# A change to a kernel

A Trainium2 kernel in Tile for eight cores. Each change is traced through the code before it is run; then its result is given, and at the end why.

## The reference

~~~python
import jax
import jax.numpy as jnp
from jax import lax
import numpy as np
D_MODEL = 1024
BATCH = 1
SEQ = 512
DEPTH = 1
CHUNK = 64
EPS = 1e-6
NEG_INF = -1e30
CONV_CH = 512
CONV_K = 31
N_Q_HEADS = 8
N_KV_HEADS = 2
HEAD_DIM = 64
Q_GROUP = N_Q_HEADS // N_KV_HEADS
ATTN_WIDTH = N_Q_HEADS * HEAD_DIM
KV_WIDTH = N_KV_HEADS * HEAD_DIM
WINDOW = 128
WINDOW_CHUNKS = WINDOW // CHUNK
BAND = WINDOW_CHUNKS * CHUNK
N_BRANCH = 2
OFF_CONV = 0
OFF_Q = OFF_CONV + 2 * CONV_CH
OFF_K = OFF_Q + ATTN_WIDTH
OFF_V = OFF_K + KV_WIDTH
OFF_GATE = OFF_V + KV_WIDTH
IN_COLS = OFF_GATE + N_BRANCH * D_MODEL
PEER_HEADS = 8
PEER_NKEYS = 128
PEER_N = PEER_NKEYS * PEER_NKEYS
PEER_QDIM = 256
PEER_HALF = PEER_QDIM // 2
PEER_TOPK = 16
PEER_BLOCK = 128
N_MOD = 6
kernel_name = "hybrid_conv_swa_peer_block"
def rms_norm(x, g):
    x32 = x.astype(jnp.float32)
    y = x32 * lax.rsqrt(jnp.mean(x32 * x32, axis=-1, keepdims=True) + EPS)
    return (y * g.astype(jnp.float32)).astype(x.dtype)
def layer_norm(x, g, b):
    x32 = x.astype(jnp.float32)
    mu = jnp.mean(x32, axis=-1, keepdims=True)
    var = jnp.mean(jnp.square(x32 - mu), axis=-1, keepdims=True)
    y = (x32 - mu) * lax.rsqrt(var + EPS)
    return (y * g.astype(jnp.float32) + b.astype(jnp.float32)).astype(x.dtype)
def alibi_slopes(n):
    return jnp.asarray(2.0 ** (-8.0 * np.arange(1, n + 1) / n), dtype=jnp.float32)
def conformer_conv(a, w_dw, b_dw, ln_g, ln_b, w_pw):
    u = a[..., :CONV_CH] * jax.nn.sigmoid(a[..., CONV_CH:])
    y = lax.conv_general_dilated(
        u, w_dw[:, None, :].astype(u.dtype), window_strides=(1,),
        padding=[(CONV_K - 1, 0)],
        dimension_numbers=("NWC", "WIO", "NWC"), feature_group_count=CONV_CH)
    y = layer_norm(y + b_dw, ln_g, ln_b)
    return jax.nn.silu(y) @ w_pw
def _band(t):
    n_chunks = t.shape[1]
    tp = jnp.pad(t, ((0, 0), (WINDOW_CHUNKS - 1, 0), (0, 0), (0, 0), (0, 0)))
    return jnp.concatenate([tp[:, w:w + n_chunks] for w in range(WINDOW_CHUNKS)], axis=2)
def window_attention(q, k, v, sinks):
    b, s, _ = q.shape
    n_chunks = s // CHUNK
    q = q.reshape(b, n_chunks, CHUNK, N_KV_HEADS, Q_GROUP, HEAD_DIM) * (HEAD_DIM ** -0.5)
    kb = _band(k.reshape(b, n_chunks, CHUNK, N_KV_HEADS, HEAD_DIM))
    vb = _band(v.reshape(b, n_chunks, CHUNK, N_KV_HEADS, HEAD_DIM))
    scores = jnp.einsum("bcqkgd,bcjkd->bkgcqj", q, kb).astype(jnp.float32)
    qi = jnp.arange(CHUNK)[:, None]
    j = jnp.arange(BAND)[None, :]
    dist = jnp.abs(qi + (WINDOW_CHUNKS - 1) * CHUNK - j).astype(jnp.float32)
    valid = (jnp.arange(n_chunks)[:, None] + j // CHUNK - (WINDOW_CHUNKS - 1)) >= 0
    slopes = alibi_slopes(N_Q_HEADS).reshape(N_KV_HEADS, Q_GROUP)
    scores = scores - slopes[:, :, None, None, None] * dist
    scores = jnp.where(valid[:, None, :], scores, NEG_INF)
    sink = sinks.astype(jnp.float32).reshape(N_KV_HEADS, Q_GROUP)[None, :, :, None, None, None]
    m = jnp.maximum(jnp.max(scores, axis=-1, keepdims=True), sink)
    p = jnp.exp(scores - m)
    p = p / (jnp.sum(p, axis=-1, keepdims=True) + jnp.exp(sink - m))
    o = jnp.einsum("bkgcqj,bcjkd->bcqkgd", p.astype(vb.dtype), vb)
    return o.reshape(b, s, ATTN_WIDTH)
def peer(xn, w_pq, sub_keys, u, v):
    b, s, d = xn.shape
    t = b * s
    xf = xn.reshape(t, d)
    q = (xf @ w_pq).reshape(t, PEER_HEADS, 2, PEER_HALF)
    sc = jnp.einsum("thpd,hpnd->thpn", q, sub_keys).astype(jnp.float32)
    vals, idx = lax.top_k(sc, PEER_TOPK)
    cand = (vals[:, :, 0, :, None] + vals[:, :, 1, None, :]).reshape(t, PEER_HEADS, PEER_TOPK * PEER_TOPK)
    cidx = (idx[:, :, 0, :, None] * PEER_NKEYS + idx[:, :, 1, None, :]).reshape(t, PEER_HEADS, PEER_TOPK * PEER_TOPK)
    best, pos = lax.top_k(cand, PEER_TOPK)
    eidx = jnp.take_along_axis(cidx, pos, axis=-1)
    g = jax.nn.softmax(best, axis=-1).astype(xn.dtype)
    n_blk = t // PEER_BLOCK
    eidx = eidx.reshape(n_blk, PEER_BLOCK, PEER_HEADS * PEER_TOPK)
    g = g.reshape(n_blk, PEER_BLOCK, PEER_HEADS * PEER_TOPK)
    xb = xf.reshape(n_blk, PEER_BLOCK, d)
    def block(args):
        xt, it, gt = args
        ue = jnp.take(u, it, axis=0)
        act = jax.nn.gelu(jnp.einsum("td,tkd->tk", xt, ue), approximate=False) * gt
        ve = jnp.take(v, it, axis=0)
        return jnp.einsum("tk,tkd->td", act, ve)
    out = lax.map(block, (xb, eidx, g))
    return out.reshape(b, s, d)
def setup_float32(seed: int = 0) -> dict:
    key = jax.random.key(0)
    ks = jax.random.split(key, 24)
    f32 = jnp.float32
    nrm = lambda k, shape, sc: jax.random.normal(k, shape, f32) * sc
    return {
        "x": nrm(ks[0], (BATCH, SEQ, D_MODEL), 1.0),
        "c": nrm(ks[1], (BATCH, D_MODEL), 1.0),
        "w_ada": nrm(ks[2], (DEPTH, D_MODEL, N_MOD * D_MODEL), D_MODEL ** -0.5),
        "b_ada": nrm(ks[3], (DEPTH, N_MOD * D_MODEL), 0.02),
        "g_norm1": 1.0 + nrm(ks[4], (DEPTH, D_MODEL), 0.02),
        "w_in": nrm(ks[5], (DEPTH, D_MODEL, IN_COLS), D_MODEL ** -0.5),
        "w_dw": nrm(ks[6], (DEPTH, CONV_K, CONV_CH), CONV_K ** -0.5),
        "b_dw": nrm(ks[7], (DEPTH, CONV_CH), 0.02),
        "ln_g": 1.0 + nrm(ks[8], (DEPTH, CONV_CH), 0.02),
        "ln_b": nrm(ks[9], (DEPTH, CONV_CH), 0.02),
        "w_conv_out": nrm(ks[10], (DEPTH, CONV_CH, D_MODEL), CONV_CH ** -0.5),
        "w_attn_out": nrm(ks[11], (DEPTH, ATTN_WIDTH, D_MODEL), ATTN_WIDTH ** -0.5),
        "attn_sinks": nrm(ks[12], (DEPTH, N_Q_HEADS), 0.5),
        "w_out": nrm(ks[13], (DEPTH, D_MODEL, D_MODEL), D_MODEL ** -0.5),
        "g_norm2": 1.0 + nrm(ks[14], (DEPTH, D_MODEL), 0.02),
        "w_pq": nrm(ks[15], (DEPTH, D_MODEL, PEER_HEADS * PEER_QDIM), D_MODEL ** -0.5),
        "sub_keys": nrm(ks[16], (DEPTH, PEER_HEADS, 2, PEER_NKEYS, PEER_HALF), PEER_HALF ** -0.5),
        "peer_u": nrm(ks[17], (DEPTH, PEER_N, D_MODEL), D_MODEL ** -0.5),
        "peer_v": nrm(ks[18], (DEPTH, PEER_N, D_MODEL), PEER_TOPK ** -0.5),
        "g_final": 1.0 + nrm(ks[19], (D_MODEL,), 0.02),
    }
def reference_float32(x, c, w_ada, b_ada, g_norm1, w_in, w_dw, b_dw, ln_g, ln_b, w_conv_out, w_attn_out,
              attn_sinks, w_out, g_norm2, w_pq, sub_keys, peer_u, peer_v, g_final):
    cond = jax.nn.silu(c)
    h = x
    for l in range(DEPTH):
        mod = (cond @ w_ada[l] + b_ada[l])[:, None, :]
        shift1, scale1, gate1, shift2, scale2, gate2 = jnp.split(mod, N_MOD, axis=-1)
        n1 = rms_norm(h, g_norm1[l]) * (1 + scale1) + shift1
        z = n1 @ w_in[l]
        branch_a = conformer_conv(z[..., OFF_CONV:OFF_Q], w_dw[l], b_dw[l], ln_g[l], ln_b[l], w_conv_out[l])
        attn = window_attention(z[..., OFF_Q:OFF_K], z[..., OFF_K:OFF_V], z[..., OFF_V:OFF_GATE], attn_sinks[l])
        branch_b = attn @ w_attn_out[l]
        gates = jax.nn.sigmoid(z[..., OFF_GATE:])
        merged = gates[..., :D_MODEL] * branch_a + gates[..., D_MODEL:] * branch_b
        h = h + gate1 * (merged @ w_out[l])
        n2 = rms_norm(h, g_norm2[l]) * (1 + scale2) + shift2
        h = h + gate2 * peer(n2, w_pq[l], sub_keys[l], peer_u[l], peer_v[l])
    return rms_norm(h, g_final)
_drawn_inputs = setup_float32
def setup_float32(seed=0):
    import zlib
    import numpy as np
    out = dict(_drawn_inputs(seed))
    spreads = {}
    factors = {'b_ada': 2.745,
     'g_norm1': 5.462,
     'b_dw': 6.081,
     'ln_g': 27.589,
     'ln_b': 27.118,
     'attn_sinks': 8.0,
     'g_norm2': 16.569,
     'g_final': 7.839}
    for name, (base, spread) in spreads.items():
        noise = np.random.default_rng([zlib.crc32(name.encode()), seed]).standard_normal(out[name].shape)
        drawn = base * np.exp(spread * noise) if base else spread * noise
        out[name] = jnp.asarray(drawn.astype(out[name].dtype))
    for name, factor in factors.items():
        out[name] = (out[name] * factor).astype(out[name].dtype)
    return out
def setup_inputs():
    return {k: jnp.asarray(v).astype(jnp.bfloat16) for k, v in setup_float32(0).items()}
def reference(**inputs):
    out = reference_float32(**{k: v.astype(jnp.float32) for k, v in inputs.items()})
    return jax.tree.map(lambda v: v.astype(jnp.bfloat16), out)
~~~

## The kernel

This version passes the check below. Parts that the changes do not touch are left out, as marked.

~~~python
import numpy as np
import concourse.bass as bass
from concourse import mybir
BF = mybir.dt.bfloat16
F32 = mybir.dt.float32
I32 = mybir.dt.int32
ALU = mybir.AluOpType
ACT = mybir.ActivationFunctionType
AX = mybir.AxisListType
GROUPS = [list(range(8))]
CORES = ("core_a", "core_b", "hbm")
EPS = 1e-6
def input_shard_spec():
    return {
        "w_dw": (None, None, CORES),
        "b_dw": (None, CORES),
        "attn_sinks": (None, CORES),
        "w_pq": (None, None, CORES),
        "peer_u": (None, CORES, None),
        "peer_v": (None, CORES, None),
    }
def _core_table():
    q = np.arange(64)[:, None]
    j = np.arange(128)[None, :]
    dist = np.abs(q + 64 - j).astype(np.float32)
    out = np.zeros((8, 128, 256), np.float32)
    for h in range(8):
        b = -(2.0 ** (-(h + 1))) * dist
        first = b.copy()
        first[:, :64] = -1e30
        out[h, :64, 0:128], out[h, 64:, 0:128] = first, b
        out[h, :64, 128:256], out[h, 64:, 128:256] = b, b
    return out
def _parity_table():
    out = np.zeros((8, 128, 3), np.float32)
    for h in range(8):
        out[h, :, h % 2] = 1.0
    out[:, :64, 2], out[:, 64:, 2] = 1.0, 0.5
    return out
def kernel(tc, ins, outs):
    nc = tc.nc
    pid = nc.partition_id()
    V, S, T, P, SY = nc.vector, nc.scalar, nc.tensor, nc.gpsimd, nc.sync
# ... lines 44 to 46 left out
    with ExitStack() as st:
        sb = st.enter_context(tc.sbuf_pool(name="sb", bufs=1))
        ps = st.enter_context(tc.psum_pool(name="ps", bufs=1))
        cur = [sb]
        def tl(shape, dt, name, tag=None, bufs=None, pool=None):
            kw = {}
            if tag:
                kw["tag"] = tag
            if bufs:
                kw["bufs"] = bufs
            return (pool or cur[0]).tile(shape, dt, name=name, **kw)
        def mmt(name, shape=(128, 512), dt=F32):
            return ps.tile(list(shape), dt, name=name, tag="mm", bufs=2)
        def hht(name, shape=(128, 512), dt=F32):
            return ps.tile(list(shape), dt, name=name, tag="hh", bufs=3)
        def trt(name, shape=(128, 1024), dt=BF):
            return ps.tile(list(shape), dt, name=name, tag="tr", bufs=2)
        def smt(name, shape, dt=F32):
            return ps.tile(list(shape), dt, name=name, tag="sm", bufs=1)
        def bc(ap, shape):
            return ap.broadcast_to(shape)
        def rsqrt(name, xx, shape, steps=2, fill=lambda: None):
            yy = tl(shape, I32, name + "_y", tag="rq_y" + str(shape[1]))
            V.tensor_scalar(yy[:], xx.bitcast(I32), -0.5, float(0x5F3759DF), ALU.mult, ALU.add)
            yf = yy[:].bitcast(F32)
            uu = tl(shape, F32, name + "_u", tag="rq_u" + str(shape[1]))
            for _ in range(steps):
                fill()
                V.scalar_tensor_tensor(uu[:], yf, -0.5, yf, ALU.mult, ALU.mult)
                fill()
                V.tensor_tensor(uu[:], uu[:], xx, ALU.mult)
                fill()
                V.scalar_tensor_tensor(yf, uu[:], 1.5, yf, ALU.add, ALU.mult)
            return yf
        def after(inst, *befores):
            for b in befores:
                tc.add_manual_dep(inst.ins, b.ins.name,
                                  mybir.DependencyInfo(mybir.DependencyClass.Sync, mybir.DependencyReason.DATA),
                                  reason="load order")
            return inst
        bulk = []
        def load(out, in_, depth=4):
            d = SY.dma_start(out=out, in_=in_)
            if len(bulk) >= depth:
                after(d, bulk[-depth])
            bulk.append(d)
            return d
        def exchange(dst, src, pat, kind):
            with tc.collective(replica_groups=GROUPS, shared_outs=[dst], sems=1) as cc:
                inc = cc.remote_dma_broadcast_einops(dst, src, remote_sem=cc.sems[0], **{kind: pat})
                cc.wait_inc(cc.sems[0], inc, acquire=[dst])
        def alltoall(dst, src):
            exchange(dst, src, "R p S f -> S p R f", "rearrange")
        def allgather(dst, src):
            return exchange(dst, src, "R p f -> S p R f", "repeat")
        wco = tl([128, 2, 4, 1024], BF, "wco", tag="L0")
        wout = tl([128, 8, 1024], BF, "wout", tag="L1")
        ust = [tl([128, 8, 1024], BF, "ust%d" % i, tag="L%d" % (2 + i)) for i in range(2)]
        wpq = tl([128, 8, 256], BF, "wpq")
        uT = tl([128, 8, 2048], BF, "uT")
        n2a = tl([128, 8, 8, 64], BF, "n2a")
        vca = tl([128, 14], F32, "vca")
        vec = tl([128, 24], F32, "vec")
        lnv = tl([128, 9], F32, "lnv")
        mod1 = tl([128, 8, 2], F32, "mod1")
        mod2 = tl([128, 8, 4], F32, "mod2")
        G2 = tl([128, 8], F32, "G2")
        ga1h = tl([128, 8], F32, "ga1h")
        xoT = tl([128, 8, 64], F32, "xoT")
        kT16 = tl([128, 16, 128], BF, "kT16")
        ryy = tl([128, 8, 64], BF, "ryy")
        ryo = tl([128, 8, 64], BF, "ryo")
        rg = tl([128, 8, 128], BF, "rg")
        tab = tl([128, 256], F32, "tab")
        ptab = tl([128, 3], F32, "ptab")
        iota8 = tl([128, 128, 8], BF, "iota8")
        ident = tl([128, 128], BF, "ident")
        on512 = tl([128, 128], BF, "on512")
        on1024 = tl([128, 128], BF, "on1024")
        eps1 = tl([1, 128], BF, "eps1")
        ones1 = tl([1, 128], BF, "ones1")
        iota_i = tl([128, 128], I32, "iota_i")
        iota_b = tl([128, 128], BF, "iota_b")
        iota16 = tl([128, 16, 16], BF, "iota16")
        SEG = [(0, 1, 16), (1, 1, 8), (2, 2, 5), (4, 4, 3), (8, 8, 1)]
        NS = sum(n * m for _, n, m in SEG)
        pos_i = tl([128, NS], I32, "pos_i")
        early = tc.sbuf_pool(name="early", bufs=1)
        cur[0] = early.__enter__()
        manual = st.enter_context(ExitStack())
        ET = mybir.EngineType
        manual.enter_context(tc.manual_schedule(engines={ET.PE, ET.Activation, ET.DVE, ET.SP, ET.Pool}))
        ident_f = tl([128, 128], F32, "ident_f")
        P.memset(ident_f[:], 0.0)
# ... lines 141 to 176 left out
        SY.dma_start(out=rowc[:], in_=ins["c"][0].rearrange("(k p) -> k p", p=128))
        S.dma_start(out=x[:, 0], in_=xr[:, 0])
        S.activation(warm[:], ones1[:], ACT.Tanh)
        bar = ins["b_ada"][0]
        S.dma_start(out=rowb[0:2], in_=bar[bass.ds(pid * 256, 256)].rearrange("(k p) -> k p", p=128))
        S.dma_start(out=rows[0:8], in_=ins["g_norm1"][0].rearrange("(k p) -> k p", p=128))
# ... lines 183 to 192 left out
        def keep_warm(n):
            for _ in range(n):
                T.matmul(idle[:], ones_b[:], up[:, 0:512], start=True, stop=True)
# ... lines 196 to 212 left out
        def xt_pe(t):
            tpx = tpxs[t] = trt("tpx")
            for k in range(8):
                T.transpose(tpx[:, k * 128:(k + 1) * 128], x[:, t, k * 128:(k + 1) * 128], ident[:])
            S.activation(junk[:], x[:, t], ACT.Square, accum_out=ssq[:, t:t + 1])
        def xt_dve(t):
            V.tensor_copy(xT[:, :, t * 128:(t + 1) * 128], tpxs[t][:].rearrange("p (k c) -> p k c", k=8))
        def modulation(w, n, b0, dst, tag, send=True):
            mps = smt("mod_ps" + tag, (128, n, 2))
            for m in range(n):
                for k in range(8):
                    T.matmul(mps[:, m, :], w[:, k, m * 128:(m + 1) * 128], cc2[:, k, :], start=(k == 0), stop=(k == 7))
            own = tl([128, n], F32, "modo" + tag) if send else dst
            V.tensor_tensor(own[:], mps[:, :, 0], bada[:, b0:b0 + n], ALU.add)
            last = V.tensor_tensor(own[:], own[:], mps[:, :, 1], ALU.add)
            if send:
                allgather(dst, own[:])
            return last
        xt_pe(0)
        xt_dve(0)
        tpg = trt("tp_g", (128, 64))
        T.transpose(tpg[:, 0:2], rowb[0:2], ident[0:2, 0:2])
        V.tensor_copy(vca[:, 8:10], tpg[:, 0:2])
        mod_own = modulation(wada, 2, 0, mod1[:], "1")
        xt_pe(1)
        xt_dve(1)
        tpb = trt("tp_b", (128, 64))
        T.transpose(tpb[:, 0:8], rows[0:8], ident[0:8, 0:8])
        V.tensor_copy(vec[:, 0:8], tpb[:, 0:8])
        keep_warm(2)
# ... lines 243 to 246 left out
        W = ins["w_in"][0].rearrange("(k p) n -> p k n", p=128)
# ... lines 248 to 250 left out
        for i in range(7):
            d0, n, off = pieces[i]
            ld = SY.dma_start(out=win[:, :, d0:d0 + n], in_=W[:, :, bass.ds(off, n)])
            if i == 1:
                after(ld, mod_own)
        rows3 = tl([9, 128], BF, "rows3")
        sink = tl([128, 1], BF, "sink")
        wcr = [ins[n][0].rearrange("(r p) n -> p r n", p=128) for n in ("w_conv_out", "w_attn_out")]
        ur = ins["peer_u"][0].rearrange("(i p) d -> p i d", p=128)
        wor = ins["w_out"][0].rearrange("(k p) n -> p k n", p=128)
        wqr = ins["w_pq"][0].rearrange("(k p) n -> p k n", p=128)
        kr = ins["sub_keys"][0].rearrange("h s (g a) d -> (h s g) a d", a=16)
        wada2 = tl([128, 8, 512], BF, "wada2", tag="e1")
        small = [lambda: SY.dma_start(out=rows3[0:4], in_=ins["ln_g"][0].rearrange("(k p) -> k p", p=128)),
                 lambda: SY.dma_start(out=rows3[4:8], in_=ins["ln_b"][0].rearrange("(k p) -> k p", p=128)),
                 lambda: SY.dma_start(out=rows3[8:9, 0:64], in_=ins["b_dw"][:, :]),
                 lambda: SY.dma_start(out=rows3[8:9, 64:128], in_=ins["b_dw"][:, :]),
                 lambda: SY.dma_start(out=tab[:], in_=table[bass.ds(pid, 1)].rearrange("o p j -> (o p) j")),
                 lambda: SY.dma_start(out=sink[:], in_=ins["attn_sinks"][:, :].broadcast_to([128, 1])),
                 lambda: SY.dma_start(out=rowb[2:6], in_=bar[bass.ds(pid * 512 + 2048, 512)].rearrange("(k p) -> k p", p=128)),
                 lambda: SY.dma_start(out=rows[8:16], in_=ins["g_norm2"][0].rearrange("(k p) -> k p", p=128)),
                 lambda: SY.dma_start(out=rows[16:24], in_=ins["g_final"].rearrange("(k p) -> k p", p=128))]
        def next_small():
            if small:
                small.pop(0)()
        for i in range(4):
            load(wada2[:, 2 * i:2 * i + 2], wr[:, 2 * i:2 * i + 2, bass.ds(pid * 512 + 2048, 512)])
            next_small()
        for a in range(2):
            for i in range(4):
                load(wco[:, a, i], wcr[a][:, i])
                next_small()
        mv1 = mod1[:].rearrange("p r m -> p (r m)")
# ... lines 284 to 294 left out
        ms = tl([128, 4], F32, "ms")
        filler = [lambda k=k: V.tensor_scalar(wg[:, k, 128:256], win[:, k, 128:256], G1[:, k:k + 1], None, ALU.mult) for k in range(8)]
        tpw = trt("tp_w", (128, 64))
        T.transpose(tpw[:, 32:48], rows2[:], ident[0:16, 0:16])
        keep_warm(2)
        par = [ptab[:, 0:1], ptab[:, 1:2]]
# ... lines 301 to 303 left out
        dwm = tl([128, 16, 128], BF, "dwm")
        filler[2:2] = [lambda: V.tensor_scalar(wd[:], tpw[:, 32:48], 0.5, None, ALU.mult),
                       lambda: V.tensor_scalar(idp[:, 0], id2[:], par[0], None, ALU.mult),
                       lambda: V.tensor_scalar(idp[:, 1], id2[:], par[1], None, ALU.mult)]
        def dwm_v(r):
            for i in r:
                V.tensor_scalar(dwm[:, i], idpf, wd[:, i:i + 1], None, ALU.mult)
        def fill():
            if filler:
                filler.pop(0)()
        def scale_s(o0, ks):
            for k in ks:
                S.activation(wg[:, k, o0:o0 + 128], win[:, k, o0:o0 + 128], ACT.Copy, scale=G1[:, k:k + 1])
# ... lines 317 to 344 left out
        MB = [(0, 128), (128, 128), (256, 128), (384, 128), (512, 64)]
        bps = {}
        def zmm(m, z=None, ks=range(8), w=None, first=True, last=True):
            o0, n = MB[m]
            z = z or mmt("z%d" % m)
            for k in ks:
                T.matmul(z[:n], wg[:, k, o0:o0 + n] if w is None else w[:, k], xT[:, k, :],
                         start=(k == 0 and first), stop=(k == 7 and last))
            return z
        def zsum(m):
            o0, n = MB[m]
            b = bps[m] = smt("bz%d" % m, (128, 2))
            for k in range(8):
                T.matmul(b[:n], win[:, k, o0:o0 + n], S1[:, k], start=(k == 0), stop=(k == 7))
        def zbias(m):
            n, b = MB[m][1], bps[m]
            sc = {0: 1.0, 4: 1.0, 1: ptab[:, 2:3], 2: 0.5, 3: 0.5}[m]
            V.tensor_scalar(bz[:n, m:m + 1], b[:n, 0:1], b[:n, 1:2], sc, ALU.add, ALU.mult)
# ... lines 363 to 385 left out
        def taps(r):
            for i in r:
                T.matmul(yp[:], dwm[:, i, :], up[:, 2 * i:2 * i + 512], start=(i == 0), stop=(i == 15))
# ... lines 389 to 421 left out
        def exps(r):
            for i in r:
                S.activation(s[:, i], s[:, i], ACT.Exp, bias=nm[:, i:i + 1], accum_out=den[:, i:i + 1])
# ... lines 425 to 432 left out
        misc = [tl([128, 512], F32, "misc%d" % i, tag=t) for i, t in enumerate(("b5", "zcs", "b4"))]
        def ut(n=1, eng="s"):
            for _ in range(n):
                i = ut.i
                ut.i += 1
                tpu = hht("tpu", (128, 1024), BF)
                for k in range(8):
                    T.transpose(tpu[:, k * 128:(k + 1) * 128], ust[i // 8][:, i % 8, k * 128:(k + 1) * 128], ident[:])
                def evac(i=i, tpu=tpu):
                    (S.copy if eng == "s" else V.tensor_copy)(uT[:, :, i * 128:(i + 1) * 128], tpu[:].rearrange("p (k e) -> p k e", k=8))
                if eng == "d":
                    later.append(evac)
                else:
                    evac()
        ut.i = 0
        later = []
        def meansq(name, src, on, n, w=64):
            p = smt(name, (128, w))
            for r in range(n):
                T.matmul(p[:], on[:], src[:, r], start=(r == 0), stop=False)
            T.matmul(p[:], eps1[:], ones1[:, 0:w], start=False, stop=True)
            return p
        sg = tl([128, 8, 2, 64], BF, "sg")
        def gate_mult(g):
            V.tensor_tensor(misc[1 + g][:], zg[g][:], rb[:], ALU.mult)
        def gate_tanh(g):
            return S.activation(sg[:, :, g, :], misc[1 + g][:].rearrange("p (s t) -> p s t", s=8), ACT.Tanh, bias=bz[:, 2 + g:3 + g], scale=0.5)
# ... lines 460 to 519 left out
        own2 = tl([128, 4], F32, "own2")
        dsts = [ryo[:], rgs[0], rgs[1], mod2[:]]
        with tc.collective(replica_groups=GROUPS, shared_outs=dsts, sems=4) as cc:
            def send(j, src, **pat):
                return cc.remote_dma_broadcast_einops(dsts[j], src, remote_sem=cc.sems[j], **pat)
            a2a = dict(rearrange="R p S f -> S p R f")
            S.activation(lt[:], d[:], ACT.Tanh)
            S.copy(so[:].rearrange("p s t -> p (s t)"), op[:])
            incs = [send(0, so[:], **a2a)]
            sent = gate_tanh(0)
            for i in range(3, 5):
                after(load(ust[0][:, i], ur[:, i], 3), sent)
            incs.append(send(1, sg[:, :, 0], **a2a))
            V.scalar_tensor_tensor(sy2[:], lt[:], 1.0, d[:], ALU.add, ALU.mult)
            zbias(3)
            gate_mult(1)
            sent = gate_tanh(1)
            for i in range(5, 14):
                after(load(ust[i // 8][:, i % 8], ur[:, i], 3), sent)
            for i in range(2):
                load(wpq[:, 4 * i:4 * i + 4], wqr[:, 4 * i:4 * i + 4], 3)
            load(ust[1][:, 6], ur[:, 14], 3)
            incs.append(send(2, sg[:, :, 1], **a2a))
            bap = mmt("bap", (128, 8, 64))
            for m in range(8):
                for r in range(4):
                    T.matmul(bap[:, m], wco[:, 0, r, m * 128:(m + 1) * 128], sy2[:, r], start=(r == 0), stop=(r == 3))
            for j in range(2):
                cc.wait_inc(cc.sems[j], incs[j], acquire=[dsts[j]])
            o4 = tl([128, 4, 64], BF, "o4")
            V.tensor_tensor(o4[:], ryo[:, 0::2], ryo[:, 1::2], ALU.add)
            tpr = trt("tp_rowb", (128, 64))
            T.transpose(tpr[:, 0:6], rowb[:], ident[0:6, 0:6])
            V.tensor_copy(vca[:, 10:14], tpr[:, 2:6])
            modulation(wada2, 4, 2, own2[:], "2", False)
            incs.append(send(3, own2[:], repeat="R p f -> S p R f"))
            for j in range(2, 4):
                cc.wait_inc(cc.sems[j], incs[j], acquire=[dsts[j]])
        V.tensor_copy(xoT[:], xT[:, :, bass.ds(pid * 64, 64)])
        bbp = mmt("bbp", (128, 8, 64))
        for m in range(8):
            for r in range(4):
                T.matmul(bbp[:, m], wco[:, 1, r, m * 128:(m + 1) * 128], o4[:, r], start=(r == 0), stop=(r == 3))
        tpb2 = trt("tp_g2", (128, 64))
        T.transpose(tpb2[:, 0:24], rows[:], ident[0:24, 0:24])
        ut(2)
        ut(1, "d")
        early.__exit__(None, None, None)
        cur[0] = st.enter_context(tc.sbuf_pool(name="late", bufs=1, reuse_waits="tile"))
        t1 = tl([128, 8, 64], F32, "t1")
        t2 = tl([128, 8, 64], F32, "t2")
        mg = tl([128, 8, 64], BF, "mg")
        half = [slice(0, 4), slice(4, 8)]
        V.scalar_tensor_tensor(t1[:], rgs[0], 1.0, bap[:], ALU.add, ALU.mult)
        mops = []
        V.scalar_tensor_tensor(t2[:], rgs[1], 1.0, bbp[:], ALU.add, ALU.mult)
        V.tensor_tensor(mg[:], t1[:], t2[:], ALU.add)
        V.tensor_copy(vec[:, 8:24], tpb2[:, 8:24])
        V.scalar_tensor_tensor(G2[:], sc2, 1.0, g2v, ALU.add, ALU.mult)
        V.tensor_scalar(ga1h[:], ga1, 0.5, None, ALU.mult)
        for f in later:
            f()
        h = tl([128, 8, 64], F32, "h")
        hsq = tl([128, 8, 64], BF, "hsq")
        mops = [mmt("mop", (128, 4, 64)) for a in range(2)]
        for a in range(2):
            for m in range(4):
                for k in range(8):
                    T.matmul(mops[a][:, m], wout[:, k, (4 * a + m) * 128:(4 * a + m + 1) * 128], mg[:, k], start=(k == 0), stop=(k == 7))
        for a in range(2):
            for k in range(4):
                V.scalar_tensor_tensor(h[:, 4 * a + k], mops[a][:, k], ga1h[:, 4 * a + k:4 * a + k + 1], xoT[:, 4 * a + k], ALU.mult, ALU.add)
            S.activation(hsq[:, 4 * a:4 * a + 4], h[:, 4 * a:4 * a + 4], ACT.Square)
        ut(2)
        hsp = meansq("hsp", hsq, on1024, 8)
        hn = tl([128, 8, 64], F32, "hn")
        V.tensor_tensor(hn[:], h[:], bc(G2[:].unsqueeze(2), [128, 8, 64]), ALU.mult)
        hr = rsqrt("hr", hsp[:], [128, 64])
        n2 = tl([128, 8, 64], BF, "n2")
        ut(3)
        dsts = [n2a[:, :, ks].rearrange("p r k t -> p r (k t)") for ks in half]
        with tc.collective(replica_groups=GROUPS, shared_outs=dsts, sems=2) as cc:
            incs = []
            for a in range(2):
                ks = half[a]
                V.tensor_tensor(hn[:, ks], hn[:, ks], bc(hr.unsqueeze(1), [128, 4, 64]), ALU.mult)
                last = V.tensor_tensor(n2[:, ks], hn[:, ks], bc(sh2[:, ks].unsqueeze(2), [128, 4, 64]), ALU.add)
                incs.append(cc.remote_dma_broadcast_einops(dsts[a], n2[:, ks].rearrange("p k t -> p (k t)"),
                                                           remote_sem=cc.sems[a], repeat="R p f -> S p R f"))
            for a in range(2):
                cc.wait_inc(cc.sems[a], incs[a], acquire=[dsts[a]])
        keys = tl([128, 16, 128], BF, "keys")
        after(load(ust[1][:, 7], ur[:, 15]), last)
        for i in range(2):
            after(load(keys[:, 8 * i:8 * i + 8], kr[:, 8 * i:8 * i + 8]), last)
        while ut.i < 15:
            ut(1, "vs"[ut.i % 2])
        qs = tl([128, 8, 2, 64], BF, "qs")
        gel = tl([128, 16, 512], BF, "gel", tag="L2", pool=sb)
        def hidden(*tiles):
            for i in tiles:
                hp = hht("hp")
                for k in range(8):
                    T.matmul(hp[:], uT[:, k, i * 128:(i + 1) * 128], n2a[:, :, k, :], start=(k == 0), stop=(k == 7))
                S.activation(gel[:, i], hp[:], ACT.Gelu)
        qps = [mmt("qp") for c in range(2)]
        for a in range(2):
            for c in range(2):
                for k in range(4 * a, 4 * a + 4):
                    T.matmul(qps[c][:], wpq[:, k, c * 128:(c + 1) * 128], n2a[:, :, k, :], start=(k == 0), stop=(k == 7))
        for c in range(2):
            qp = qps[c]
            (V.tensor_copy if c else S.copy)(qs[:, :, c, :], qp[:].rearrange("p (s t) -> p s t", s=8))
        qb = tl([128, 8, 2, 64], BF, "qb")
        alltoall(qb[:].rearrange("p h c t -> p h (c t)"), qs[:].rearrange("p s c t -> p s (c t)"))
        hidden(0)
        tpk = [trt("tpk") for i in range(2)]
        for i in range(2):
            for j in range(8):
                T.transpose(tpk[i][:, j * 128:(j + 1) * 128], keys[:, i * 8 + j], ident[:])
            V.tensor_copy(kT16[:].rearrange("p h (g a) -> p a h g", a=16)[:, i * 8:i * 8 + 8],
                          tpk[i][:].rearrange("p (a h g) -> p a h g", a=8, g=8))
        hidden(1)
        ut(1)
        key = tl([128, 8, 128], I32, "key")
        for i in range(2):
            scp = mmt("scp", (128, 4, 128))
            for g in range(4):
                for h2 in range(2):
                    hd, hf = h2 * 4 + i * 2 + g // 2, g % 2
                    first = T.matmul(scp[h2 * 64:h2 * 64 + 64, g], qb[:, hd, hf], kT16[:, hd * 2 + hf], start=True, stop=True)
            V.scalar_tensor_tensor(key[:, 4 * i:4 * i + 4], scp[:].bitcast(I32), -128, bc(iota_i[:].unsqueeze(1), [128, 4, 128]),
                                   ALU.bitwise_and, ALU.bitwise_or)
        vs = [tl([128, 8, 1024], BF, "v%d" % i, tag="L%d" % i, pool=sb) for i in range(2)]
        vr = ins["peer_v"][0].rearrange("(i p) d -> p i d", p=128)
        for i in range(16):
            after(load(vs[i // 8][:, i % 8], vr[:, i]), first)
        keyf = key[:].bitcast(F32)
        key2 = tl([128, 8, 128], F32, "key2")
        vv = tl([128, 8, 16], F32, "vv")
        def top16(dst, src, tmp, n):
            for g0 in range(0, n, 2):
                for g in (g0, g0 + 1):
                    V.max(dst[:, g, 0:8], src[:, g])
                for g in (g0, g0 + 1):
                    V.match_replace(tmp[:, g], dst[:, g, 0:8], src[:, g], -3e38)
                for g in (g0, g0 + 1):
                    V.max(dst[:, g, 8:16], tmp[:, g])
        top16(vv, keyf, key2, 8)
        vq = vv[:].rearrange("p (h q) k -> p h q k", q=2)
        idi = tl([128, 8, 16], I32, "idi")
        V.tensor_scalar(idi[:], vv[:].bitcast(I32), 127, None, ALU.bitwise_and)
        hidden(2, 3)
        idx = tl([128, 8, 16, 16], BF, "idx", tag="fa", bufs=2)
        S.copy(idx[:], bc(idi[:].unsqueeze(3), [128, 8, 16, 16]))
        cand = tl([128, 4, NS], F32, "cand")
        o = 0
# ... lines 677 to 688 left out
        eb = tl([128, 4, 16], F32, "eb")
        V.tensor_tensor(eb[:], best[:], bc(best[:, :, 0:1], [128, 4, 16]), ALU.subtract)
        hidden(4, 5)
        S.activation(eb[:], eb[:], ACT.Exp)
        pa = tl([128, 4, 2, 16], I32, "pa")
        V.tensor_scalar(pa[:, :, 0], best[:].bitcast(I32), 4, 15, ALU.logical_shift_right, ALU.bitwise_and)
        V.tensor_scalar(pa[:, :, 1], best[:].bitcast(I32), 15, None, ALU.bitwise_and)
        pab = tl([128, 8, 16], BF, "pab")
        V.tensor_copy(pab[:], pa[:].rearrange("p h q k -> p (h q) k"))
        msk = tl([128, 8, 16, 16], BF, "msk", tag="fa", bufs=2)
        V.tensor_tensor(msk[:], bc(pab[:].unsqueeze(2), [128, 8, 16, 16]), bc(iota16[:].unsqueeze(1), [128, 8, 16, 16]), ALU.is_equal)
        V.tensor_tensor(msk[:], msk[:], idx[:], ALU.mult)
        for w in (8, 4, 2):
# ... lines 702 to 708 left out
        V.reciprocal(esum[:], esum[:])
        V.tensor_tensor(pk[:, 2].rearrange("p (h k) -> p h k", h=4), eb[:], bc(esum[:].unsqueeze(2), [128, 4, 16]), ALU.mult)
        hidden(6, 7, 8)
        tpq = trt("tpq", (128, 3, 64))
        for q in range(3):
            for h2 in range(2):
                a = h2 * 64
                T.transpose(tpq[a:a + 64, q], pk[a:a + 64, q], ident[a:a + 64, a:a + 64])
        pkT = tl([128, 3, 64], BF, "pkT")
        V.tensor_copy(pkT[:], tpq[:])
        arxb = tl([128, 8 * 16 * 64], BF, "arxb", tag="L3", pool=sb)
        CH = [(0, 32), (32, 16), (48, 16)]
        arx = [arxb[:, 128 * t0:128 * (t0 + n)].rearrange("p (r i t) -> p r i t", r=8, i=16) for t0, n in CH]
        for c, (c0, cn) in enumerate(CH):
            asnd = tl([128, 8, 16, cn], BF, "asnd%d" % c)
            asv = asnd[:].rearrange("p s i t -> p (s i) t")
            for g in range(cn // 8):
                t0 = c0 + g * 8
                oj = tl([128, 128, 8], BF, "oj", bufs=2)
                oi = tl([128, 128, 8], BF, "oi", bufs=2)
                def pbc(q):
                    return bc(pkT[:, q, t0:t0 + 8].unsqueeze(1), [128, 128, 8])
                V.tensor_tensor(oi[:], iota8[:], pbc(0), ALU.is_equal)
                V.tensor_tensor(oj[:], iota8[:], pbc(1), ALU.is_equal)
# ... lines 733 to 735 left out
                for q4 in range(2):
                    ap_ = mmt("aps", (128, 4, 128))
                    for tt in range(4):
                        T.matmul(ap_[:, tt], oj[:, :, q4 * 4 + tt], oi[:, :, q4 * 4 + tt], start=True, stop=True)
                    S.copy(asv[:, :, g * 8 + q4 * 4:g * 8 + q4 * 4 + 4], ap_[:].rearrange("p t i -> p i t"))
            alltoall(arx[c].rearrange("p r i t -> p r (i t)"), asnd[:].rearrange("p s i t -> p s (i t)"))
        h2 = tl([128, 8, 64], F32, "h2")
        fsq = tl([128, 8, 64], BF, "fsq")
        gelt = gel[:].rearrange("p i (r t) -> p i r t", r=8)
        outr = outs[0][0].rearrange("(r t) d -> t r d", r=8)
        def tk(c):
            return slice(CH[c][0], CH[c][0] + CH[c][1])
        def gate_experts(c):
            for i in range(16):
                g4 = gelt[:, i, :, tk(c)]
                V.tensor_tensor(g4, g4, arx[c][:, :, i, :], ALU.mult)
        def project(c, d0, n, between={}, send=True):
            cn = CH[c][1]
            osnd = tl([128, 8, n * cn], BF, "osnd", tag="osnd", bufs=2)
            orx = tl([128, 8, n * cn], BF, "orx", tag="orx", bufs=2)
            ov = osnd[:].rearrange("p s (d t) -> p s d t", d=n)
            for dd in range(n):
                db = d0 + dd
                opp = hht("opp", (128, 8, cn))
                for i in range(16):
                    T.matmul(opp[:], vs[i // 8][:, i % 8, db * 128:(db + 1) * 128], gelt[:, i, :, tk(c)], start=(i == 0), stop=(i == 15))
                S.activation(ov[:, :, dd, :], opp[:], ACT.Copy, scale=ga2[:, db:db + 1])
                if dd in between:
                    between[dd]()
            if send:
                alltoall(orx[:], osnd[:])
                return c, d0, n, orx
            return c, d0, n, orx, osnd
        def combine(c, d0, n, orx, last=False):
            cn = CH[c][1]
            dbs = slice(d0, d0 + n)
            if last:
                osum = mmt("osp", (128, n * cn))
                for r in range(8):
                    T.matmul(osum[:], ident[:], orx[:, r], start=(r == 0), stop=(r == 7))
            else:
                osum = tl([128, n * cn], F32, "osum%d" % (n * cn))
                V.tensor_reduce(osum[:], orx[:].rearrange("p r x -> p x r"), AX.X, ALU.add)
            V.tensor_tensor(h2[:, dbs, tk(c)], osum[:].rearrange("p (d t) -> p d t", d=n), h[:, dbs, tk(c)], ALU.add)
            V.tensor_tensor(fsq[:, dbs, tk(c)], h2[:, dbs, tk(c)], h2[:, dbs, tk(c)], ALU.mult)
        fbs = {}
        def normalize(c):
            cn = CH[c][1]
            fsp = meansq("fsp", fsq[:, :, tk(c)], on1024, 8, cn)
            fo = tl([128, 8, cn], F32, "fo%d" % cn, bufs=2)
            V.tensor_tensor(fo[:], h2[:, :, tk(c)], bc(gfv.unsqueeze(2), [128, 8, cn]), ALU.mult)
            fr = rsqrt("fr%d" % c, fsp[:], [128, cn])
            fbs[c] = tl([128, 2, 4, cn], BF, "fb%d" % cn, bufs=2)
            fov = fo[:].rearrange("p (k b) t -> p b k t", b=2)
            for b in range(2):
                V.tensor_tensor(fbs[c][:, b], fov[:, b], bc(fr.unsqueeze(1), [128, 4, cn]), ALU.mult)
        def rows_of(c):
            cn = CH[c][1]
            m = 32 // cn
            np_ = 128 // m
            tpf = trt("tpf", (128, 2, 128))
            for a in range(np_ // 32):
                for b in range(2):
                    T.transpose(tpf[32 * a:32 * a + 32, b], fbs[c][:, b, m * a:m * (a + 1)].rearrange("p k t -> p (k t)"), ident[:])
            fs = tl([128, 256], BF, "fs", bufs=2)
            V.tensor_copy(fs[0:np_], tpf[0:np_].rearrange("p a b -> p (a b)"))
            fa = tl([128, 8, 256], BF, "fa", tag="fa", bufs=2)
            return fa[0:np_], fs[0:np_]
        def write(c, fa, engines):
            cn = CH[c][1]
            for a in range(4):
                engines[a % len(engines)].dma_start(out=outr[tk(c)][:, :, a * 256:(a + 1) * 256], in_=fa[a * cn:a * cn + cn])
        def exchange2(c, fa, fs, orx, osnd):
            with tc.collective(replica_groups=GROUPS, shared_outs=[fa, orx[:]], sems=2) as cc:
                i0 = cc.remote_dma_broadcast_einops(fa, fs, remote_sem=cc.sems[0], repeat="R p f -> S p R f")
                i1 = cc.remote_dma_broadcast_einops(orx[:], osnd[:], remote_sem=cc.sems[1], rearrange="R p S f -> S p R f")
                cc.wait_inc(cc.sems[0], i0, acquire=[fa])
                cc.wait_inc(cc.sems[1], i1, acquire=[orx[:]])
        for c in range(3):
            gate_experts(c)
        rows = {}
        def take_rows(c):
            rows[c] = rows_of(c)
        p0 = project(0, 0, 4)
        p1 = project(0, 4, 4, {2: lambda: combine(*p0)})
        p2 = project(1, 0, 4, {2: lambda: combine(*p1), 3: lambda: normalize(0)})
        *p3, osnd3 = project(1, 4, 4, {1: lambda: combine(*p2), 2: lambda: take_rows(0)}, send=False)
        exchange2(0, *rows[0], p3[3], osnd3)
        p4 = project(2, 0, 5, {2: lambda: write(0, rows[0][0], [SY]), 3: lambda: (combine(*p3), normalize(1))})
        *p5, osnd5 = project(2, 5, 3, {1: lambda: take_rows(1)}, send=False)
        exchange2(1, *rows[1], p5[3], osnd5)
        combine(*p4)
        warm2 = mmt("warm2")
        for i in range(4):
            T.matmul(warm2[:], ident[:], gel[:, 15], start=True, stop=True)
        combine(*p5, last=True)
        normalize(2)
        take_rows(2)
        write(1, rows[1][0], [SY])
        allgather(*rows[2])
        write(2, rows[2][0], [SY, S])
~~~

## The check

Each version is built for the chip and then run in the instruction-level simulator with its race detector on. The run must end, and the outputs must be finite and agree with the reference within bounds. A version can fail by a data race, a semaphore race, a deadlock, NaN or inf, wrong values, a read of memory that it has not written, or a refusal by the build. The simulator fills memory that was never written with NaN and refuses most reads of bytes that still belong to an earlier tile. Tile gives a tile its slot at its first write; tiles of one tag take their slots in the order in which the code first writes them, while other ready work may be reordered; a deadlock over slots is found when the kernel is built.

## Change 1, to the kernel above

~~~diff
--- before.py
+++ after.py
@@ -16,6 +16,7 @@
         "b_dw": (None, CORES),
         "attn_sinks": (None, CORES),
         "w_pq": (None, None, CORES),
+        "sub_keys": (None, CORES, None, None, None),
         "peer_u": (None, CORES, None),
         "peer_v": (None, CORES, None),
     }
@@ -114,6 +115,7 @@
         ga1h = tl([128, 8], F32, "ga1h")
         xoT = tl([128, 8, 64], F32, "xoT")
         kT16 = tl([128, 16, 128], BF, "kT16")
+        kTo = tl([128, 2, 128], BF, "kTo")
         ryy = tl([128, 8, 64], BF, "ryy")
         ryo = tl([128, 8, 64], BF, "ryo")
         rg = tl([128, 8, 128], BF, "rg")
@@ -259,7 +261,7 @@
         ur = ins["peer_u"][0].rearrange("(i p) d -> p i d", p=128)
         wor = ins["w_out"][0].rearrange("(k p) n -> p k n", p=128)
         wqr = ins["w_pq"][0].rearrange("(k p) n -> p k n", p=128)
-        kr = ins["sub_keys"][0].rearrange("h s (g a) d -> (h s g) a d", a=16)
+        keys = tl([128, 2, 128], BF, "keys")
         wada2 = tl([128, 8, 512], BF, "wada2", tag="e1")
         small = [lambda: SY.dma_start(out=rows3[0:4], in_=ins["ln_g"][0].rearrange("(k p) -> k p", p=128)),
                  lambda: SY.dma_start(out=rows3[4:8], in_=ins["ln_b"][0].rearrange("(k p) -> k p", p=128)),
@@ -268,6 +270,7 @@
                  lambda: SY.dma_start(out=tab[:], in_=table[bass.ds(pid, 1)].rearrange("o p j -> (o p) j")),
                  lambda: SY.dma_start(out=sink[:], in_=ins["attn_sinks"][:, :].broadcast_to([128, 1])),
                  lambda: SY.dma_start(out=rowb[2:6], in_=bar[bass.ds(pid * 512 + 2048, 512)].rearrange("(k p) -> k p", p=128)),
+                 lambda: SY.dma_start(out=keys[:], in_=ins["sub_keys"][0][0].rearrange("s n d -> n s d")),
                  lambda: SY.dma_start(out=rows[8:16], in_=ins["g_norm2"][0].rearrange("(k p) -> k p", p=128)),
                  lambda: SY.dma_start(out=rows[16:24], in_=ins["g_final"].rearrange("(k p) -> k p", p=128))]
         def next_small():
@@ -548,6 +551,10 @@
                 cc.wait_inc(cc.sems[j], incs[j], acquire=[dsts[j]])
             o4 = tl([128, 4, 64], BF, "o4")
             V.tensor_tensor(o4[:], ryo[:, 0::2], ryo[:, 1::2], ALU.add)
+            bbp = mmt("bbp", (128, 8, 64))
+            for m in range(8):
+                for r in range(4):
+                    T.matmul(bbp[:, m], wco[:, 1, r, m * 128:(m + 1) * 128], o4[:, r], start=(r == 0), stop=(r == 3))
             tpr = trt("tp_rowb", (128, 64))
             T.transpose(tpr[:, 0:6], rowb[:], ident[0:6, 0:6])
             V.tensor_copy(vca[:, 10:14], tpr[:, 2:6])
@@ -556,10 +563,10 @@
             for j in range(2, 4):
                 cc.wait_inc(cc.sems[j], incs[j], acquire=[dsts[j]])
         V.tensor_copy(xoT[:], xT[:, :, bass.ds(pid * 64, 64)])
-        bbp = mmt("bbp", (128, 8, 64))
-        for m in range(8):
-            for r in range(4):
-                T.matmul(bbp[:, m], wco[:, 1, r, m * 128:(m + 1) * 128], o4[:, r], start=(r == 0), stop=(r == 3))
+        tpk = trt("tpk", (128, 2, 128))
+        for a in range(2):
+            T.transpose(tpk[:, a], keys[:, a], ident[:])
+        S.copy(kTo[:], tpk[:])
         tpb2 = trt("tp_g2", (128, 64))
         T.transpose(tpb2[:, 0:24], rows[:], ident[0:24, 0:24])
         ut(2)
@@ -598,7 +605,8 @@
         n2 = tl([128, 8, 64], BF, "n2")
         ut(3)
         dsts = [n2a[:, :, ks].rearrange("p r k t -> p r (k t)") for ks in half]
-        with tc.collective(replica_groups=GROUPS, shared_outs=dsts, sems=2) as cc:
+        dsts.append(kT16[:].rearrange("p (r s) n -> p r (s n)", r=8))
+        with tc.collective(replica_groups=GROUPS, shared_outs=dsts, sems=3) as cc:
             incs = []
             for a in range(2):
                 ks = half[a]
@@ -606,13 +614,11 @@
                 last = V.tensor_tensor(n2[:, ks], hn[:, ks], bc(sh2[:, ks].unsqueeze(2), [128, 4, 64]), ALU.add)
                 incs.append(cc.remote_dma_broadcast_einops(dsts[a], n2[:, ks].rearrange("p k t -> p (k t)"),
                                                            remote_sem=cc.sems[a], repeat="R p f -> S p R f"))
-            for a in range(2):
+            incs.append(cc.remote_dma_broadcast_einops(dsts[2], kTo[:].rearrange("p s n -> p (s n)"), remote_sem=cc.sems[2], repeat="R p f -> S p R f"))
+            for a in range(3):
                 cc.wait_inc(cc.sems[a], incs[a], acquire=[dsts[a]])
-        keys = tl([128, 16, 128], BF, "keys")
         after(load(ust[1][:, 7], ur[:, 15]), last)
-        for i in range(2):
-            after(load(keys[:, 8 * i:8 * i + 8], kr[:, 8 * i:8 * i + 8]), last)
-        while ut.i < 15:
+        while ut.i < 12:
             ut(1, "vs"[ut.i % 2])
         qs = tl([128, 8, 2, 64], BF, "qs")
         gel = tl([128, 16, 512], BF, "gel", tag="L2", pool=sb)
@@ -624,21 +630,18 @@
                 S.activation(gel[:, i], hp[:], ACT.Gelu)
         qps = [mmt("qp") for c in range(2)]
         for a in range(2):
+            if a:
+                ut(2)
             for c in range(2):
                 for k in range(4 * a, 4 * a + 4):
                     T.matmul(qps[c][:], wpq[:, k, c * 128:(c + 1) * 128], n2a[:, :, k, :], start=(k == 0), stop=(k == 7))
+        ut(1, "v")
         for c in range(2):
             qp = qps[c]
             (V.tensor_copy if c else S.copy)(qs[:, :, c, :], qp[:].rearrange("p (s t) -> p s t", s=8))
         qb = tl([128, 8, 2, 64], BF, "qb")
         alltoall(qb[:].rearrange("p h c t -> p h (c t)"), qs[:].rearrange("p s c t -> p s (c t)"))
         hidden(0)
-        tpk = [trt("tpk") for i in range(2)]
-        for i in range(2):
-            for j in range(8):
-                T.transpose(tpk[i][:, j * 128:(j + 1) * 128], keys[:, i * 8 + j], ident[:])
-            V.tensor_copy(kT16[:].rearrange("p h (g a) -> p a h g", a=16)[:, i * 8:i * 8 + 8],
-                          tpk[i][:].rearrange("p (a h g) -> p a h g", a=8, g=8))
         hidden(1)
         ut(1)
         key = tl([128, 8, 128], I32, "key")
@@ -720,7 +723,7 @@
         CH = [(0, 32), (32, 16), (48, 16)]
         arx = [arxb[:, 128 * t0:128 * (t0 + n)].rearrange("p (r i t) -> p r i t", r=8, i=16) for t0, n in CH]
         for c, (c0, cn) in enumerate(CH):
-            asnd = tl([128, 8, 16, cn], BF, "asnd%d" % c)
+            asnd = tl([128, 8, 16, cn], BF, "asnd%d" % c, tag="asnd%d" % c)
             asv = asnd[:].rearrange("p s i t -> p (s i) t")
             for g in range(cn // 8):
                 t0 = c0 + g * 8
@@ -779,32 +782,33 @@
             V.tensor_tensor(h2[:, dbs, tk(c)], osum[:].rearrange("p (d t) -> p d t", d=n), h[:, dbs, tk(c)], ALU.add)
             V.tensor_tensor(fsq[:, dbs, tk(c)], h2[:, dbs, tk(c)], h2[:, dbs, tk(c)], ALU.mult)
         fbs = {}
-        def normalize(c):
+        BW = [2, 2, 4]
+        def normalize(c, fsp=None):
             cn = CH[c][1]
-            fsp = meansq("fsp", fsq[:, :, tk(c)], on1024, 8, cn)
+            fsp = fsp or meansq("fsp", fsq[:, :, tk(c)], on1024, 8, cn)
             fo = tl([128, 8, cn], F32, "fo%d" % cn, bufs=2)
             V.tensor_tensor(fo[:], h2[:, :, tk(c)], bc(gfv.unsqueeze(2), [128, 8, cn]), ALU.mult)
             fr = rsqrt("fr%d" % c, fsp[:], [128, cn])
-            fbs[c] = tl([128, 2, 4, cn], BF, "fb%d" % cn, bufs=2)
-            fov = fo[:].rearrange("p (k b) t -> p b k t", b=2)
-            for b in range(2):
-                V.tensor_tensor(fbs[c][:, b], fov[:, b], bc(fr.unsqueeze(1), [128, 4, cn]), ALU.mult)
+            bw = BW[c]
+            fbs[c] = tl([128, bw, 8 // bw, cn], BF, "fb%d" % cn, bufs=2)
+            V.tensor_tensor(fbs[c][:].rearrange("p b k t -> p k b t"), fo[:].rearrange("p (k b) t -> p k b t", b=bw),
+                            bc(fr.unsqueeze(1).unsqueeze(1), [128, 8 // bw, bw, cn]), ALU.mult)
         def rows_of(c):
-            cn = CH[c][1]
+            cn, bw = CH[c][1], BW[c]
             m = 32 // cn
-            np_ = 128 // m
-            tpf = trt("tpf", (128, 2, 128))
+            np_ = 8 // bw * cn
+            tpf = trt("tpf", (128, bw, 128))
             for a in range(np_ // 32):
-                for b in range(2):
+                for b in range(bw):
                     T.transpose(tpf[32 * a:32 * a + 32, b], fbs[c][:, b, m * a:m * (a + 1)].rearrange("p k t -> p (k t)"), ident[:])
-            fs = tl([128, 256], BF, "fs", bufs=2)
-            V.tensor_copy(fs[0:np_], tpf[0:np_].rearrange("p a b -> p (a b)"))
-            fa = tl([128, 8, 256], BF, "fa", tag="fa", bufs=2)
-            return fa[0:np_], fs[0:np_]
+            fs = tl([128, 512], BF, "fs", bufs=2)
+            V.tensor_copy(fs[0:np_, 0:128 * bw], tpf[0:np_].rearrange("p a b -> p (a b)"))
+            fa = tl([128, 8, 256], BF, "fa", tag="fa", bufs=2) if bw == 2 else tl([128, 8, 512], BF, "fa4", tag="asnd0")
+            return fa[0:np_], fs[0:np_, 0:128 * bw]
         def write(c, fa, engines):
-            cn = CH[c][1]
-            for a in range(4):
-                engines[a % len(engines)].dma_start(out=outr[tk(c)][:, :, a * 256:(a + 1) * 256], in_=fa[a * cn:a * cn + cn])
+            cn, w = CH[c][1], 128 * BW[c]
+            for a in range(8 // BW[c]):
+                engines[a % len(engines)].dma_start(out=outr[tk(c)][:, :, a * w:(a + 1) * w], in_=fa[a * cn:a * cn + cn])
         def exchange2(c, fa, fs, orx, osnd):
             with tc.collective(replica_groups=GROUPS, shared_outs=[fa, orx[:]], sems=2) as cc:
                 i0 = cc.remote_dma_broadcast_einops(fa, fs, remote_sem=cc.sems[0], repeat="R p f -> S p R f")
@@ -828,8 +832,14 @@
         warm2 = mmt("warm2")
         for i in range(4):
             T.matmul(warm2[:], ident[:], gel[:, 15], start=True, stop=True)
+        fsp = smt("fsp", (128, 16))
+        T.matmul(fsp[:], eps1[:], ones1[:, 0:16], start=True, stop=False)
+        for r in range(5):
+            T.matmul(fsp[:], on1024[:], fsq[:, r, tk(2)], start=False, stop=False)
         combine(*p5, last=True)
-        normalize(2)
+        for r in range(5, 8):
+            T.matmul(fsp[:], on1024[:], fsq[:, r, tk(2)], start=False, stop=(r == 7))
+        normalize(2, fsp)
         take_rows(2)
         write(1, rows[1][0], [SY])
         allgather(*rows[2])
~~~

### Trace

1. The hunks in order.
- Shard spec: `sub_keys` is split on its head axis.
- `kTo` [128,2,128] BF is added to `sb`, 512 bytes per partition.
- `kr` goes; `keys` [128,2,128] is made at a point where `cur[0]` is `early`.
- `small` gains one load, into `keys`.
- `bbp` (tag `mm`) moves into the four-semaphore collective, ahead of `tpr`.
- `tpk` (tag `tr`) holds two transposes; `S.copy(kTo[:], tpk[:])` follows.
- The n2 collective gets a third destination, `kT16`, and `sems=3`.
- The old key loads and 16 transposes go; `ut` calls are redistributed.
- `asnd%d` gets an explicit tag; `fa4` uses tag `asnd0`.
- `BW=[2,2,4]` changes `normalize`, `rows_of`, `write`; `fs` widens to 512.
- The last mean square is split around `combine(*p5, last=True)`.

2. Key load. Each core has shape (1,1,2,128,128); `[0][0]` leaves [2,128,128], and "s n d -> n s d" gives [128,2,128], the shape of `keys`. Is the load emitted before its read? `next_small()` runs 4 + 8 = 12 times and the list has 10 entries; `keys` is the eighth, so it is issued during the `wco` loads. The later `g_norm2` and `g_final` entries are the ninth and tenth, still inside 12. The reader, `T.transpose(tpk[:, a], keys[:, a], ident[:])`, comes before `early.__exit__`. Closed.

3. Key layout. Before, partition (h s g) and column a meant n = 16g + a, and `kT16` was written as "p h (g a)", so `kT16[d, 2h+s, n]`. Now the transpose of `keys[n, s, d]` gives `kTo[d, s, n]`, and destination view "p (r s) n -> p r (s n)" with r=8 puts core r's block at rows 2r, 2r+1. The reader uses `kT16[:, hd * 2 + hf]`. Is core r head r? `w_pq` is split over the same `CORES`, and `qb` indexes heads by sending core through `alltoall`; `sub_keys` has the same core order. The layouts agree. The transposes write bf16 to PSUM with unit step and 128 columns, an even count, as the Trainium skill asks on PSUM. ScalarE may read PSUM at any dtype and writes SBUF here.

4. `bbp` moved. It reads `o4` (just written from `ryo`, whose semaphore 0 was waited for) and `wco[:, 1]`, loaded earlier. The `mm` order remains `bap`, `bbp`; `modulation` uses `sm`, so no `mm` tile was crossed. Could two cores block each other? `bbp` waits for peers' send 0; send 0 needs `so` on each peer and is issued ahead of its `bbp`. Send 3 then follows. No cycle. `bap` and `bbp` are both still live until `t1`, `t2`; two slots hold them, and the next `mm` tile, `mops`, is first written after `mg`, hence after both reads.

5. `tr` slots, two. Sequence: `tpr`, `tpk`, `tpb2`. `tpb2` reuses the slot of `tpr`, whose reader `V.tensor_copy(vca[:, 10:14], ...)` is earlier. `tpk` is released by the ScalarE copy. The next `tr` tile is `tpq`, much later, after both. Closed.

6. n2 collective. Indices: `dsts` has three entries, `incs` receives two in the loop and one after it, and `for a in range(3)` waits on semaphore a with increment a. Each semaphore has one stream, so no wait can be met by another's increment. Shapes: source `kTo` as [128,256], destination [128,8,256], matching the n2 broadcasts (4*64 = 256). `kT16` is declared in `shared_outs`; its printed local writer was the removed copy, so nothing printed competes with the peers. The readers, the `scp` matmuls, come after `acquire=[dsts[2]]`. Is `kTo` complete when sent? Its only writer is the `S.copy`, earlier in program order and a tracked dependency.

7. `ut` count. Printed calls before the while: 2 + 1 + 2 + 3 = 8. The while brings it to 12, then `ut(2)` gives 14, `ut(1, "v")` 15, and `ut(1)` after `hidden(1)` 16. Could calls in the omitted stretch push the counter past 12? Rows 3 to 14 of `ust` are loaded only inside the four-semaphore collective, and row 15 later still, all after that stretch, so at most three can have been consumed: 8 + 3 = 11. The total remains 16. Index 15 reads `ust[1][:, 7]`, whose load precedes it. `gel` takes tag `L2` from `ust[0]`; indices 0 to 7 are finished before `hidden(0)`. `arxb` takes `L3` after index 15 is read.

8. `ut(2)` lies between the halves of the two `qps` groups. Does a transpose clear their written bits? It clears those of its own bank; `tpu` is in `hh`, `qps` in `mm`, and each 2 KiB tile fills a bank. The partial sums survive. The three `hh` slots are evacuated by ScalarE or VectorE copies that depend only on those transposes.

9. `fa4` on `asnd0`. Bytes: `asnd0` is 8*16*32*2 = 8192; `fa4` is 8*512*2 = 8192. `tl` passes `name` and no variable binds the tile inside it, and names such as "oj" with `bufs=2` already act as tags; so the explicit tag creates no extra slot. Would peers write `fa4` while `asnd0` is still being sent? `fa4` is first written in `allgather(*rows[2])`, and its slot needs the release of all `asnd0` accessors, the send included. The `idx`, `msk`, `fa` chain loses its fifth tile, leaving four in two slots. Space: the late pool loses 4096 for `keys` and gains 1024 for two `fs`; `sb` gains 512. In the early phase the growth is 1024; the total is not formable.

10. Rows. c=0: bw 2, m 1, np_ 128. c=1: m 2, np_ 4*16 = 64. Both equal the old values. c=2: bw 4, m 2, np_ 32; one `a`, four transposes of 32 columns into `tpf[0:32, b]`, 1024 bytes. Partition is k*16+t, column b*128+d; the block is 4k+b, so the feature is k*512 + b*128 + d. `write` sends `fa[a*16:a*16+16]` to columns a*512 onward, for a = 0, 1. They match. Destination and source of `allgather` are [32,8,512] and [32,512]. The merged multiply has three free dims; `msk` against `pab` needs three that do not merge and is already a `tensor_tensor`, so the form is available. `fr` with two unsqueezes broadcasts to [128, 8/bw, bw, cn], and the output view is permuted the same way.

11. Split mean square. `fsp` starts with `eps1` (start=True) and adds r = 0..4. Are those `fsq` rows written? `p4` is project(2, 0, 5), so `combine(*p4)` writes 0:5; `combine(*p5)` writes 5:8 before r = 5..7. All eight rows plus epsilon are summed once, stop at r = 7. The interleaved `osp` group is in an `mm` bank, so its start does not clear `fsp`. The one `sm` slot was last `normalize(1)`'s, read by its `rsqrt` before; no other `smt` lies between. `fsp or meansq(...)` receives a tile, and an ordinary object or a length of 128 is true.

12. Weighing. No fault was found. The riskiest new access is the peers' remote write into `kT16`, closed by `cc.wait_inc(cc.sems[a], incs[a], acquire=[dsts[a]])` over three entries; next is `fa4` over `asnd0`, closed by equal size and slot release. A remaining uncertainty is early-pool space, where growth is 1 KiB. The forecast is a pass.

Verdict before the run: it passes the check (chance of passing: 87 in 100).

### Result

The version passed the check.

## Why change 1 passed

A near version produced NaN or inf:

~~~text
concourse.bass_interp.WorkerFailure: Worker process crashed during simulation: 1 (exit code 1), 2 (exit code 1), 3 (exit code 1), 4 (exit code 1), 5 (exit code 1), 6 (exit code 1), 7 (exit code 1), 8 (exit code 1)
Worker 1 raised bass_rust.NonfiniteError: tpu_1141 has 131072 nan elements, 100%
(The other workers' errors are in this exception's `raised`, and on stderr.)
~~~

From that version to this one:

~~~diff
--- before.py
+++ after.py
@@ -618,4 +618,5 @@
             for a in range(3):
                 cc.wait_inc(cc.sems[a], incs[a], acquire=[dsts[a]])
+        after(load(ust[1][:, 7], ur[:, 15]), last)
         while ut.i < 12:
             ut(1, "vs"[ut.i % 2])
~~~

The change rewrites the block after the n2 collective: the key loads and their 16 transposes go, and the `ut` calls are moved. The load between them, `after(load(ust[1][:, 7], ur[:, 15]), last)`, is the only printed writer of block 15 of `ust`; the loads in the four-semaphore collective cover `ur[:, 3]` to `ur[:, 14]`.

All 16 blocks are consumed. The printed calls make 2 + 1 + 2 + 3 = 8, plus whatever the left-out lines consume; `while ut.i < 12` levels the count at 12, and `ut(2)`, `ut(1, "v")` and the `ut(1)` after `hidden(1)` take 12 to 15. The last one transposes `ust[1][:, 7]`.

The near version lacks exactly that load. Its message reports a `tpu` tile with 131072 NaN elements, 100%. A `tpu` tile is 128 x 1024 = 131072 elements, so the whole transposed block was NaN. The failing instance is likely i = 15, since the message prints no index.

The rule is the checker's: memory never written holds NaN. In the version that passes, the load precedes the transpose in program order, and Tile tracks that write-to-read dependency.

On a chip. No chip run of this version is shown, and a pass in the simulator leaves that open.

The trace in hindsight. The forecast was right. Step 7 decided it: it counts the calls to 16 and names "Index 15 reads `ust[1][:, 7]`, whose load precedes it", the line the near version lacks. The last step ranked the `kT16` write and `fa4` as riskiest and did not name this load.

Step 2 is true: "the list has 10 entries; `keys` is the eighth" and "the ninth and tenth" are right, and "it is issued during the `wco` loads" needs the eighth of 12 calls, four of which come with `wada2`, so that too holds.

Step 7's bound on earlier calls leaned on left-out lines, as did step 12's early-pool space. The pass settles the space doubt for the build.

To carry over. When a change removes or moves loads and redistributes the calls that consume a buffer block by block, count the consumer's indices to the end and find one load before the read for each index, the last one included.
